# A change to a kernel

A Trainium2 kernel in raw Bass. Each change is traced through the code before it is run; then its result is given, and at the end why.

## The inputs

From the reference program:

~~~python
D_MODEL = 1024
BATCH = 1
SEQ = 2048
DEPTH = 1
DEC_BATCH = 8
DEC_SEQ = 1
PAST_LEN = 2048
PAGE_SIZE = 128
N_MIXERS = 4
W_GROUP = D_MODEL // N_MIXERS
D_MIX = N_MIXERS * W_GROUP
SC_WIDTH = 3
SSD_HEADS = 4
SSD_HEAD_DIM = W_GROUP // SSD_HEADS
SSD_GROUPS = 2
SSD_STATE = 128
SSD_CONV = 4
SSD_CHUNK = 128
SSD_CONV_DIM = W_GROUP + 2 * SSD_GROUPS * SSD_STATE
CF_WIDTH = 31
NSA_HEADS = 4
NSA_HEAD_DIM = W_GROUP // NSA_HEADS
CMP_STRIDE = 16
CMP_BLOCK = 2 * CMP_STRIDE
CMP_HIDDEN = 128
SEL_BLOCK = 64
SEL_TOPN = 16
SEL_LOCAL = 2
WINDOW = 512
Q_BLOCK = 128
KV_SLOTS = 4
NEG = -1e30
EPS = 1e-6
SPLITS = (W_GROUP, W_GROUP, W_GROUP, W_GROUP,
          W_GROUP, SSD_CONV_DIM, SSD_HEADS,
          2 * W_GROUP, W_GROUP,
          W_GROUP, 6 * NSA_HEAD_DIM, W_GROUP, 3 * NSA_HEADS)
D_IN = sum(SPLITS)
kernel_name = 'hymba_sconv_ssd_conformer_nsa_step'
~~~

The reference program's inputs, by name, type and shape:

~~~text
x_prompt: float32 [1, 2048, 1024]
x_sample: float32 [8, 1, 1024]
cache_kv: float32 [1, 160, 128, 4, 64]
cache_win: float32 [1, 8, 512, 2, 64]
state_sconv: float32 [1, 8, 2, 256]
state_ssm_conv: float32 [1, 8, 3, 768]
state_ssm: float32 [1, 8, 4, 64, 128]
state_cconv: float32 [1, 8, 30, 256]
page_table: int32 [8, 16]
c_prompt: float32 [1, 1024]
c_sample: float32 [8, 1024]
norm_g: float32 [1, 1024]
w_ada: float32 [1, 1024, 3072]
b_ada: float32 [1, 3072]
w_in: float32 [1, 1024, 3728]
w_out: float32 [1, 1024, 1024]
sc_w: float32 [1, 3, 256]
ssd_conv_w: float32 [1, 4, 768]
ssd_conv_b: float32 [1, 768]
ssd_dt_bias: float32 [1, 4]
ssd_A_log: float32 [1, 4]
ssd_D: float32 [1, 4]
ssd_norm_g: float32 [1, 256]
cf_w: float32 [1, 31, 256]
cf_b: float32 [1, 256]
cf_ln_g: float32 [1, 256]
cf_ln_b: float32 [1, 256]
q_g: float32 [1, 64]
k_g: float32 [1, 3, 64]
cmp_pe: float32 [1, 2, 32, 64]
cmp_w1: float32 [1, 2, 32, 64, 128]
cmp_b1: float32 [1, 2, 128]
cmp_w2: float32 [1, 2, 128, 64]
cmp_b2: float32 [1, 2, 64]
~~~

## The kernel

This version passes the check below. Parts that the changes do not touch are left out, as marked.

~~~python
from contextlib import ExitStack
import concourse.bass as bass
from concourse import mybir
F32 = mybir.dt.float32
I32 = mybir.dt.int32
ALU = mybir.AluOpType
ACT = mybir.ActivationFunctionType
AX = mybir.AxisListType
P = 128
D = 1024
KT = D // P
W = 256
T = 2048
NC = T // P
NS = 8
TT = T + NS
GT = 512
# ... lines 18 to 21 left out
H, HD = 4, 64
PAST = 2048
PAGES = PAST // P
NCMP = T // 16 - 1
NBLK = T // 64
# ... lines 27 to 29 left out
SCALE = HD ** -0.5
# ... lines 31 to 41 left out
PA_ROWS, PB_ROWS, PC_ROWS = 5, 38, 4
PA = 0
PB = PA + 6 * PA_ROWS
PC = PB + 2 * PB_ROWS
PEND = PC + 8 * PC_ROWS
B_SC, B_CF, B_CFB, B_LNG, B_LNB, B_SSDG = 0, 3, 34, 35, 36, 37
# ... lines 48 to 52 left out
    def link(ins):
        count[0] += 1
        ins.then_inc(sem, 1)
        eng.wait_ge(sem, count[0])
    return link
def stage_prepare(nc, k, sem):
    NV = NS + 1
    WB = 512
    NB = 3 * D // WB
    NW = 3
    with ExitStack() as ctx:
        def sb(name, shape, dt=F32):
            return ctx.enter_context(nc.sbuf_tensor(name, shape, dt))
# ... lines 66 to 96 left out
        def _(act):
            sc = k.io["sc_w"][0], k.io["cf_w"][0]
# ... lines 99 to 111 left out
        def _(pool):
# ... lines 113 to 118 left out
            one = k.ones[:, :]
# ... lines 120 to 192 left out
        def _(dve):
# ... lines 194 to 203 left out
            pc = k.par[:, PC:PEND].rearrange("p (n r) -> p n r", r=PC_ROWS)
# ... lines 205 to 219 left out
def stage_norm(nc, k, sem):
    NX = 3
    with ExitStack() as ctx:
        def sb(name, shape, dt=F32):
            return ctx.enter_context(nc.sbuf_tensor(name, shape, dt))
# ... lines 225 to 232 left out
        rows = [P] * NC + [NS]
        @block.sync
        def _(sp):
            for t in range(NC + 1):
                if t >= NX:
                    sp.wait_ge(xn_done, t - NX + 1)
                src = k.io["x_prompt"][0, t * P:(t + 1) * P, :] if t < NC else k.io["x_sample"][:, 0, :]
                sp.dma_start(x_in[0:rows[t], t % NX, :], src).then_inc(x_in0[t % NX], 16)
        @block.scalar
        def _(act):
            def head(t):
# ... lines 244 to 247 left out
                nc.scalar.activation(junk[0:r, :], x_in[0:r, t % NX, :], ACT.Square,
                                     accum_out=stat[0:r, t, 0:1]).then_inc(sq_done, 1)
# ... lines 250 to 272 left out
        def _(dve):
# ... lines 274 to 294 left out
            for half in range(2):
                src = k.ps[:, 2 * (NC % 2) + half, 0:4 * NS].rearrange("p (k n) -> p k n", n=NS)
# ... lines 297 to 316 left out
def stage_ssd_inputs(nc, k, sem):
    cols = [COL_XBC + P * j for j in range(6)] + [COL_Z, COL_Z + P]
    NJ = 6
    with ExitStack() as ctx:
        def sb(name, shape, dt=F32):
            return ctx.enter_context(nc.sbuf_tensor(name, shape, dt))
# ... lines 323 to 429 left out
def stage_ssd(nc, k, sem):
    NT = (NC + 1) * SH
    with ExitStack() as ctx:
        def sb(name, shape, dt=F32):
            return ctx.enter_context(nc.sbuf_tensor(name, shape, dt))
# ... lines 435 to 480 left out
        def _(act):
# ... lines 482 to 485 left out
            nc.scalar.activation(a_neg[:, :], a_neg[:, :], ACT.Exp).then_inc(dt_a, 1)
# ... lines 487 to 489 left out
            nc.scalar.activation(da_exp[:, :], da[0:NS, NC * SH:NT], ACT.Exp).then_inc(dt_a, 1)
            for c in range(NC):
# ... lines 492 to 494 left out
                nc.scalar.copy(b_tm[:, c % 2].rearrange("p g s -> p (g s)"), btp[:, 0:2 * P]).then_inc(bt, 1)
# ... lines 496 to 498 left out
                nc.scalar.activation(dec[:, c % 2].rearrange("p h l -> p (h l)"), log_ps, ACT.Exp).then_inc(expd, 1)
                nc.scalar.activation(grow[:, c % 2].rearrange("p h l -> p (h l)"), grow_ps, ACT.Exp).then_inc(expg, 1)
# ... lines 501 to 562 left out
        def _(dve):
# ... lines 564 to 567 left out
            v.tensor_tensor(dt3, dt3, bias_b[:, :].rearrange("p (o h) -> p o h", o=1).broadcast_to([P, NC + 1, SH]), ALU.add).then_inc(dt_v, 1)
# ... lines 569 to 583 left out
            v.tensor_tensor(da3, dt3, a_neg[:, :].rearrange("p (o h) -> p o h", o=1).broadcast_to([P, NC + 1, SH]), ALU.mult).then_inc(dt_v, 1)
            dve.wait_ge(dt_v, 3)
            def steps(c):
                if c:
                    dve.wait_ge(logs, c)
                v.tensor_tensor(aU[:, :, :], k.upper[:, :].rearrange("p (o l) -> p o l", o=1).broadcast_to([P, SH, P]),
                                da3[:, c, :].rearrange("p (h o) -> p h o", o=1).broadcast_to([P, SH, P]), ALU.mult).then_inc(au, 1)
            def inputs(c):
                dve.wait_ge(tr, c + 1)
                v.tensor_tensor(xdt[:, c % 2], tp[:, 0:2 * P].rearrange("p (h s) -> p h s", h=SH),
                                k.dt[:, c * SH:(c + 1) * SH].rearrange("p (h o) -> p h o", o=1).broadcast_to([P, SH, SP]), ALU.mult).then_inc(xd, 1)
# ... lines 595 to 675 left out
        last = m.matmul(out, k.ones[:, :], src[j], start=(j == 0), stop=(j == 1))
# ... lines 677 to 721 left out
def stage_convs(nc, k, sem):
# ... lines 723 to 733 left out
    with ExitStack() as ctx:
        def sb(name, shape, dt=F32):
            return ctx.enter_context(nc.sbuf_tensor(name, shape, dt))
# ... lines 737 to 756 left out
        def _(sp):
            st = k.io["state_cconv"][0].rearrange("(a s) r c -> (s r) a c", a=2)
            sp.dma_start(prev_rows[:, :, :], st).then_inc(prev_in, 16)
# ... lines 760 to 770 left out
        def _(pe):
# ... lines 772 to 779 left out
            def free(eng, u):
                eng.wait_ge(evac, u + 1)
# ... lines 782 to 789 left out
        def _(act):
            nu = 0
            nb = 0
            for i, (kind, j, y0) in enumerate(kinds):
# ... lines 794 to 797 left out
                for g in range(U):
# ... lines 799 to 801 left out
                    src = k.ps[:, u % 8, 0:n]
# ... lines 803 to 820 left out
        def _(dve):
# ... lines 822 to 869 left out
            v.tensor_copy(outa[:, :], k.ps[0:2 + NS, 1, 0:W]).then_inc(tails_cp, 1)
def stage_conformer_norm(nc, k, sem):
    with ExitStack() as ctx:
# ... lines 873 to 891 left out
        def _(act):
# ... lines 893 to 902 left out
            for j in range(2):
                b = PB + j * PB_ROWS
                nc.scalar.activation(acc[:, j, :], acc[:, j, :], ACT.Silu, bias=k.par[:, b + B_LNB:b + B_LNB + 1],
                                     scale=k.par[:, b + B_LNG:b + B_LNG + 1]).then_inc(swished, 1)
# ... lines 907 to 929 left out
def stage_token_major(nc, k, sem):
    parts = [(0, 384), (384, TM)]
    with ExitStack() as ctx:
        def sb(name, shape, dt=F32):
            return ctx.enter_context(nc.sbuf_tensor(name, shape, dt))
# ... lines 935 to 944 left out
        def _(sp):
            for h in range(H):
                sp.dma_start(gains[:, h, :], k.io["q_g"].broadcast_to([P, HD])).then_inc(g_in, 16)
            for i in range(2):
                sp.dma_start(gains[:, H + i, :], k.io["k_g"][0, 1 + i:2 + i, :].broadcast_to([P, HD])).then_inc(g_in, 16)
# ... lines 950 to 956 left out
            rows = k.io["kv_p"][0].rearrange("t p s d -> p t (s d)")
            sp.dma_start(rows, k.tm[:, 0:NC, W:W + 256]).then_inc(stored, 16)
            sp.dma_start(k.io["win_p"][0, 0].rearrange("(t p) s d -> p t (s d)", p=P), k.tm[:, NC - 4:NC, 512:640]).then_inc(stored, 16)
            sp.dma_start(k.io["kv_s"][0, :, 0].rearrange("n s d -> n (s d)"), k.tm[0:NS, NC, W:W + 256]).then_inc(stored, 16)
            sp.dma_start(k.io["win_s"][0, :, 511].rearrange("n s d -> n (s d)"), k.tm[0:NS, NC, 512:640]).then_inc(stored, 16)
# ... lines 962 to 976 left out
        def _(act):
            act.wait_ge(mem, 1)
            for i, (c0, c1) in enumerate(parts):
                for t in range(N1):
# ... lines 981 to 983 left out
                    nc.scalar.copy(k.tm[0:r, t, c0:c1], k.ps[0:r, u % 4, 0:c1 - c0]).then_inc(evac, 1)
# ... lines 985 to 991 left out
        def _(dve):
            v = nc.vector
            link = chain(dve, link_s)
            v.memset(k.tm[:, NC, :], 0.0).then_inc(mem, 1)
# ... lines 996 to 1011 left out
            for t in range(N1):
                dve.wait_ge(evac, N1 + t + 1)
                kk = k.tm[:, t, 384:640].rearrange("p (i d) -> p i d", d=2 * HD)[:, :, 0:HD]
# ... lines 1015 to 1018 left out
            for i in range(2):
                c = 384 + 2 * HD * i
                kk = k.tm[:, :, c:c + HD]
                link(v.tensor_tensor(kk, kk, ss_k[:, :, i:i + 1].broadcast_to([P, N1, HD]), ALU.mult))
                g = gains[:, H + i:H + i + 1, :].broadcast_to([P, N1, HD])
                v.tensor_tensor(kk, kk, g, ALU.mult).then_inc(rows_done, 1)
def stage_compress(nc, k, sem):
    NQ = 1 + NS
    NB = 3
    PAIRS = T // 2
    with ExitStack() as ctx:
        def sb(name, shape, dt=F32):
            return ctx.enter_context(nc.sbuf_tensor(name, shape, dt))
# ... lines 1032 to 1034 left out
        table = sb("table", [1, NS * PAGES], I32)
# ... lines 1036 to 1046 left out
        st = sb("kc_st", [P, 3, NQ])
# ... lines 1048 to 1050 left out
        page_in = [[sem(f"k_page_in{b}_{e}") for e in ("sp", "pool")] for b in range(NB)]
        block = ctx.enter_context(nc.Block())
        M = NCMP
# ... lines 1054 to 1056 left out
        def fetch(eng, half):
            eng.wait_ge(z["table_in"], 16)
            for u in range(4 * NS):
                if u >= NB:
                    eng.wait_ge(z["ktr"], KB + 4 + u - NB + 1)
                for pair in range(2):
                    at = 4 * u + 2 * pair + half
                    i = eng.value_load(table[0:1, at:at + 1], min_val=0, max_val=k.n_pool - 1)
                    eng.dma_start(page[half * HD:(half + 1) * HD, u % NB, pair],
                                  k.io["cache_kv"][0, bass.DynSlice(i, 1), :, 0:2, :].rearrange("o (p t) s d -> (o p) t (s d)", t=2)
                                  ).then_inc(page_in[u % NB][half], 16)
        @block.sync
        def _(sp):
            sp.dma_start(table[:, :], k.io["page_table"].rearrange("n g -> (n g)").rearrange("(o m) -> o m", o=1)).then_inc(z["table_in"], 16)
            for i in range(2):
# ... lines 1072 to 1074 left out
                sp.dma_start(b2[:, i, :], k.io["cmp_b2"][0, i:i + 1, :].broadcast_to([P, HD])).then_inc(z["par_in"], 16)
                sp.dma_start(staging[stage_rows[i], :], k.extra_dram[i]).then_inc(z["blk_in"], 16)
            sp.dma_start(b1_rows[:, :], k.io["cmp_b1"][0]).then_inc(z["par_in"], 16)
            sp.dma_start(w2[:, :, :], k.io["cmp_w2"][0].rearrange("i f d -> f i d")).then_inc(z["par_in"], 16)
            sp.dma_start(kg[:, :], k.io["k_g"][0, 0:1, :].broadcast_to([P, HD])).then_inc(z["par_in"], 16)
# ... lines 1080 to 1084 left out
        def _(pe):
            m = nc.tensor
            for e in range(KB):
                if e >= 2:
                    pe.wait_ge(z["kcp"], e - 1)
# ... lines 1090 to 1092 left out
                last.then_inc(z["ktr"], 1)
            pe.wait_ge(z["kcp"], KB)
            def raw_transposes(q):
                for b4 in range(4):
                    e = q * 4 + b4
                    if q:
                        u = e - 4
                        for landed in page_in[u % NB]:
                            pe.wait_ge(landed, 32 * (u // NB + 1))
# ... lines 1102 to 1104 left out
                    for n in range(4):
                        if q == 0:
                            src = k.tm[:, 4 * b4 + n, W:W + P]
                        else:
                            src = page[:, u % NB, n % 2, n // 2, :]
                        last = m.transpose(bank[:, n * P:(n + 1) * P], src, k.ident[:, :])
                    last.then_inc(z["ktr"], 1)
# ... lines 1112 to 1147 left out
        def raw_copy(copy, q, b4):
            bank, c = k.ps[:, 3 + b4 % 2, :], slice(b4 * 256, (b4 + 1) * 256)
            for i in range(2):
                for t in range(2):
                    src = slice(t * 256, (t + 1) * 256) if q else slice(t, GT, 2)
# ... lines 1153 to 1155 left out
        def _(act):
            def hids(q):
# ... lines 1158 to 1160 left out
                for i in range(2):
                    nc.scalar.activation(hid[:, q % 2, i, 0:M], k.ps[:, 1 + q % 2, i * P:i * P + M], ACT.Silu, bias=bias1[:, i:i + 1]).then_inc(z["hidd"], 1)
            for q in range(NQ):
                for b4 in range(1, 4, 2):
                    e = q * 4 + b4
                    act.wait_ge(z["ktr"], KB + e + 1)
# ... lines 1167 to 1171 left out
                    raw_copy(nc.scalar.copy, q, b4).then_inc(z["rcp"], 1)
# ... lines 1173 to 1178 left out
            nc.scalar.activation(st[0:M, 2, :], st[0:M, 1, :], ACT.Sqrt).then_inc(z["root"], 1)
# ... lines 1180 to 1187 left out
        def _(dve):
            v = nc.vector
            link = chain(dve, z["link"])
            for e in range(KB):
                dve.wait_ge(z["ktr"], e + 1)
# ... lines 1193 to 1195 left out
                v.tensor_tensor(lo, b, hi.bitcast(F32), ALU.subtract).then_inc(z["kcp"], 1)
            def raw_copies(q):
                for b4 in range(0, 4, 2):
                    e = q * 4 + b4
                    dve.wait_ge(z["ktr"], KB + e + 1)
# ... lines 1201 to 1204 left out
                    raw_copy(v.tensor_copy, q, b4).then_inc(z["rcp"], 1)
# ... lines 1206 to 1209 left out
            dve.wait_ge(z["blk_in"], 32)
            for i, kk in enumerate(k.keys):
                for n, size in ((0, NBLK), (NBLK, 2)):
                    r = slice(HD + n, HD + n + size)
                    src = slice(stage_rows[i].start + n, stage_rows[i].start + n + size)
# ... lines 1215 to 1228 left out
            v.reciprocal(st[0:M, 1, :], st[0:M, 1, :]).then_inc(z["root_in"], 1)
# ... lines 1230 to 1238 left out
def stage_choice(nc, k, sem):
    M = NCMP
    with ExitStack() as ctx:
        def sb(name, shape, dt=F32):
            return ctx.enter_context(nc.sbuf_tensor(name, shape, dt))
# ... lines 1244 to 1246 left out
        imp, m8 = sb("imp", [P, NC, NBLK]), sb("m8", [P, NC, 16])
# ... lines 1248 to 1252 left out
        def _(pe):
# ... lines 1254 to 1260 left out
            def scores(b):
                pe.wait_ge(z["q_cp"], b + 1)
                if b >= 2:
                    pe.wait_ge(z["masked"], b - 1)
                for h in range(H):
                    last = m.matmul(k.ps[:, 2 + b % 2, h * P:h * P + M], qf[:, b % 2, h, :], k.kcT[:, 0, 0:M], start=True, stop=True)
                last.then_inc(z["sc_done"], 1)
# ... lines 1268 to 1285 left out
            pe.wait_ge(z["chosen"], 1)
# ... lines 1287 to 1290 left out
        def _(act):
            def queries(b):
# ... lines 1293 to 1295 left out
                nc.scalar.copy(qf[:, b % 2].rearrange("d h q -> d (h q)"), k.ps[0:HD, b % 2, :]).then_inc(z["q_cp"], 1)
            def exps(b):
                act.wait_ge(z["masked"], b + 1)
                for h in range(H):
                    last = nc.scalar.activation(cs[:, b % 2, h, 0:M], cs[:, b % 2, h, 0:M], ACT.Exp, scale=SCALE,
                                                bias=mx[:, b % 2, h:h + 1], accum_out=mx[:, b % 2, 8 + h:9 + h])
                last.then_inc(z["exp_done"], 1)
            def probs(b):
# ... lines 1304 to 1306 left out
                nc.scalar.copy(pcT[0:M, b % 2].rearrange("p h q -> p (h q)"), k.ps[0:M, 4 + b % 2, :]).then_inc(z["p_cp"], 1)
            def share(b):
# ... lines 1309 to 1319 left out
        def _(dve):
# ... lines 1321 to 1327 left out
            def mask(b):
# ... lines 1329 to 1335 left out
                v.tensor_scalar(mx[:, b % 2, 0:4], mx[:, b % 2, 0:4], -1e20, -SCALE, ALU.max, ALU.mult).then_inc(z["masked"], 1)
            def normalise(b):
# ... lines 1338 to 1342 left out
                v.tensor_tensor(c, c, r.rearrange("p (h o) -> p h o", o=1).broadcast_to([P, H, M]), ALU.mult).then_inc(z["probs"], 1)
# ... lines 1344 to 1349 left out
            def at(o):
# ... lines 1351 to 1372 left out
            v.tensor_scalar(e, rest[:, :, :], -2e38, NEG, ALU.is_gt, ALU.mult).then_inc(z["chosen"], 1)
            dve.wait_ge(z["bias_tr"], 1)
            v.tensor_copy(k.biasT[HD:HD + NBLK, :], k.ps[0:NBLK, 0:4, :].rearrange("p b n -> p (b n)"))
def stage_attention(nc, k, sem):
    LAG, NST, NPT = 2, 3, 3
# ... lines 1378 to 1387 left out
    for qb in range(NC):
        mine = tiles_of(qb)
        units = units_of(qb + 1) if qb + 1 < NC else []
        first, last, ready = (1, len(mine) - 4, len(mine) - 2) if len(mine) >= 6 else (0, len(mine) - 1, len(mine) - 1)
        done = 0
        for n, (kind, t) in enumerate(mine):
# ... lines 1394 to 1396 left out
            if i >= LAG and tiles[i - LAG][4]:
                b, kind = tiles[i - LAG][0:2]
# ... lines 1399 to 1412 left out
    with ExitStack() as ctx:
        def sb(name, shape, dt=F32):
            return ctx.enter_context(nc.sbuf_tensor(name, shape, dt))
# ... lines 1416 to 1433 left out
        def _(pe):
# ... lines 1435 to 1437 left out
            def scores(i):
                qb, kind, t, first, _ = tiles[i]
                if i >= NST:
                    pe.wait_ge(z["exp_done"], i - NST + 1)
                if first and kind == "sel":
                    pe.wait_ge(z["misc_rd"], misc_at["shift", qb])
                hi, lo = k.keys[0 if kind == "sel" else 1]
                R = HD + NBLK + 2
                c, bank = slice(t * P, (t + 1) * P), k.ps[:, i % NST, :]
                low = kind == "win" and t == qb - 4
                m.matmul(bank, hi[0:R, c], qhi[0:R, qb % 2, :], start=True, stop=False)
                m.matmul(bank, hi[0:R, c], qlo[0:R, qb % 2, :], start=False, stop=False)
                last = m.matmul(bank, lo[0:R, c], qhi[0:R, qb % 2, :], start=False, stop=not (low or t == qb))
                if low or t == qb:
                    last = m.matmul(bank, id_b[:, :], (lowT_b if low else upper_b)[:, :], start=False, stop=True)
                last.then_inc(z["st_done"], 1)
            def values(i):
                if i < 0:
                    return
                qb, kind, t, first, end = tiles[i]
                b = 0 if kind == "sel" else 1
                pe.wait_ge(z["exp_done"], i + 1)
                if first and qb:
                    pe.wait_ge(z["evac_" + kind], qb)
# ... lines 1462 to 1515 left out
        def _(act):
            act.wait_ge(z["ready"], 6)
            for what, n in order:
                if what == "tile":
# ... lines 1520 to 1522 left out
                    nc.scalar.activation(pT[:, n % NPT].rearrange("p h q -> p (h q)"), k.ps[:, n % NST, :], ACT.Exp,
                                         scale=SCALE).then_inc(z["exp_done"], 1)
                elif what in ("evac_sel", "evac_win"):
# ... lines 1526 to 1529 left out
                    nc.scalar.copy(oT[:, b, :], k.ps[0:VW, 5 + b, :]).then_inc(z[what], 1)
                elif what == "q":
                    act.wait_ge(z["misc_wr"], misc_at["q", n])
                    nc.scalar.copy(qhi[HD:HD + NBLK, n % 2, :].rearrange("b (h q) -> b h q", h=H),
                                   k.biasT[HD:HD + NBLK, n * P:(n + 1) * P].rearrange("p (o q) -> p o q", o=1).broadcast_to([NBLK, H, P])
                                   ).then_inc(z["bias_in"], 1)
        @block.vector
        def _(dve):
# ... lines 1538 to 1540 left out
            v.memset(qlo[HD:HD + NBLK, :, :].bitcast(F32), 0.0)
# ... lines 1542 to 1548 left out
            def misc(step, qb):
                bank = k.ps[:, MISC, :]
                if step == "shift":
                    ns, nw = (qb + 4) // 4, (qb - max(0, qb - 4) + 4) // 4
                    for b, n in ((0, ns), (1, nw)):
                        last = v.tensor_reduce(shift[:, :, b], part_max[:, b, :, 0:n], AX.X, ALU.max)
# ... lines 1555 to 1557 left out
                if step == "q":
                    r = slice(0, HD)
                    link(v.tensor_copy(qhi[r, qb % 2, :], bank[r, :]))
                    ins = v.tensor_tensor(qlo[r, qb % 2, :], bank[r, :], qhi[r, qb % 2, :].bitcast(F32), ALU.subtract)
                elif step == "shift":
                    r = slice(HD + NBLK, HD + NBLK + 2)
                    link(v.tensor_copy(qhi[r, qb % 2, :], bank[0:2, :]))
                    ins = v.tensor_tensor(qlo[r, qb % 2, :], bank[0:2, :], qhi[r, qb % 2, :].bitcast(F32), ALU.subtract)
                elif step in ("part_sel", "part_win"):
                    b = 0 if step == "part_sel" else 1
                    o = bank[:, 0:H * VW].rearrange("p (h d) -> p h d", d=VW)
                    gates = k.tm[:, qb, 640:652].rearrange("p (h b) -> p h b", b=3)[:, :, 1 + b]
                    link(v.reciprocal(wgt[:, b, :], o[:, :, HD]))
                    link(v.tensor_tensor(wgt[:, b, :], wgt[:, b, :], gates, ALU.mult))
                    ins = v.tensor_tensor(o_part[:, b, :].rearrange("p (h d) -> p h d", d=HD), o[:, :, 0:HD],
                                          wgt[:, b, :].rearrange("p (h o) -> p h o", o=1).broadcast_to([P, H, HD]), ALU.mult)
                else:
                    y = [k.yT[6 + j][:, qb * P:(qb + 1) * P] for j in range(2)]
                    link(v.tensor_tensor(y[0], bank[:, 0:P], y[0], ALU.mult))
                    ins = v.tensor_tensor(y[1], bank[:, P:2 * P], y[1], ALU.mult)
                ins.then_inc(z["misc_rd"], 1)
                if step in ("part_sel", "part_win"):
                    dve.wait_ge(z["misc_rd"], misc_at[step, qb])
                    t = o_tm[:, qb % 2, :]
                    if b == 0:
                        link(v.tensor_tensor(t, k.tm[:, qb, W:2 * W], o_part[:, 0, :], ALU.add))
                    else:
                        v.tensor_tensor(t, t, o_part[:, 1, :], ALU.add).then_inc(z["summed"], 1)
            for what, n in order:
                if what in MISC_STEPS:
                    misc(what, n)
                elif what[0] == "max":
                    _, kind, h, a, b, col = what
                    i = count["mu"]
                    count["mu"] += 1
                    dve.wait_ge(z["mu_done"], i + 1)
                    c = part_max[:, 0 if kind == "sel" else 1, h, col:col + 1]
                    v.tensor_reduce(c, k.ps[:, 3 + i % 2, 0:(b - a) * P], AX.X, ALU.max).then_inc(z["mu_read"], 1)
                    if kind == "sel" and h == H - 1 and b == n + 1:
                        dve.wait_ge(z["mu_read"], i + 1)
def choose_blocks(link, v, score, spare, out, m8, chosen):
    link(v.max(m8[:, 0:8], score))
    link(v.match_replace(spare, m8[:, 0:8], score, -3e38))
    link(v.max(m8[:, 8:16], spare))
    link(v.match_replace(out, m8[:, 8:16], spare, -3e38))
    v.tensor_scalar(score, out, -2e38, NEG, ALU.is_gt, ALU.mult).then_inc(chosen, 1)
def stage_sample_attention(nc, k, sem):
    M, Q = NCMP, NS * H
    GW = 4
# ... lines 1607 to 1616 stand in the diff
            size = 1
            for n in shape[1:]:
                size *= n
            used[0] += size
            t = small[0:shape[0], used[0] - size:used[0]]
            if len(shape) == 2:
# ... lines 1623 to 1629 stand in the diff
        snew = sb("snew", [P, 2, Q])
        scT, pc, pcT = sb("scT", [P, Q]), sb("pc_s", [Q, P]), sb("pcT_s", [P, Q])
# ... lines 1632 to 1676 stand in the diff
            link = chain(pool, z["pick"])
# ... lines 1678 to 1688 stand in the diff
                last = m.transpose(k.ps[0:HD, 6, (H + i) * NS:(H + i + 1) * NS], k.tm[0:NS, NC, c:c + HD], k.ident[0:NS, 0:NS])
            last.then_inc(z["tr0"], 1)
            pe.wait_ge(z["gm"], 1)
            m.matmul(k.ps[0:HD, 7, 0:96], one[0:NS, 0:HD], gd[:, :, :].rearrange("a n g -> a (n g)"), start=True, stop=True).then_inc(z["tr0"], 1)
            pe.wait_ge(z["cp0"], 2)
            for n in range(NS):
                last = m.matmul(k.ps[0:M, 5, n * H:(n + 1) * H], k.kcT[0:HD, 1 + n, 0:M], qT[0:HD, n, :], start=True, stop=True)
            last.then_inc(z["cs_"], 1)
            pe.wait_ge(z["sn"], 1)
            pe.wait_ge(z["gcp"], 1)
            m.matmul(k.ps[:, 7, 0:2 * Q], one[0:HD, :], prod[:, :, :].rearrange("d b q -> d (b q)"), start=True, stop=True).then_inc(z["snc"], 1)
            pe.wait_ge(z["csc"], 1)
            m.transpose(k.ps[0:Q, 6, 0:M], scT[0:M, :], k.ident[0:M, 0:M]).then_inc(z["cst"], 1)
            pe.wait_ge(z["nrm"], 1)
            pe.wait_ge(z["pick"], 3)
            m.matmul(k.ps[0:NS, 5, 0:M], pick8[:, :], pc[:, 0:M], start=True, stop=True)
            m.transpose(k.ps[0:M, 6, 0:Q], pc[:, 0:M], k.ident[0:Q, 0:Q]).then_inc(z["pp"], 1)
            pe.wait_ge(z["pcc"], 1)
# ... lines 1707 to 1772 stand in the diff
            dve.wait_ge(z["cp0"], 2)
            for b in range(2):
                kn = newT[:, 2 * b, :].rearrange("d (n o) -> d n o", o=1).broadcast_to([HD, NS, H])
                last = v.tensor_tensor(prod[:, b, :].rearrange("d (n h) -> d n h", h=H), qT[0:HD, :, :], kn, ALU.mult)
            last.then_inc(z["sn"], 1)
            dve.wait_ge(z["tr0"], 2)
            v.tensor_copy(gts[:, :, :].rearrange("d n g -> d (n g)"), k.ps[0:HD, 7, 0:96]).then_inc(z["gcp"], 1)
            dve.wait_ge(z["cs_"], 1)
            v.tensor_copy(scT[0:M, :], k.ps[0:M, 5, 0:Q]).then_inc(z["csc"], 1)
            dve.wait_ge(z["snc"], 1)
            v.tensor_copy(snew[:, :, :].rearrange("p b q -> p (b q)"), k.ps[:, 7, 0:2 * Q])
# ... lines 1784 to 1789 stand in the diff
            dve.wait_ge(z["pp"], 1)
            v.tensor_copy(pcT[0:M, :], k.ps[0:M, 6, 0:Q]).then_inc(z["pcc"], 1)
            link(v.tensor_copy(pg[:, 1:1 + M], k.ps[0:NS, 5, 0:M]))
            def at(o):
                return pg[:, 1 + o:1 + o + 4 * (NBLK - 1) + 1:4]
            b = sc[:, 0, 0:NBLK]
            link(v.scalar_tensor_tensor(out=b, in0=at(-1), scalar=0.5, in1=at(0), op0=ALU.mult, op1=ALU.add))
            link(v.tensor_tensor(b, b, at(1), ALU.add))
            link(v.tensor_tensor(b, b, at(2), ALU.add))
            link(v.scalar_tensor_tensor(out=b, in0=at(3), scalar=0.5, in1=b, op0=ALU.mult, op1=ALU.add))
# ... lines 1800 to 1832 stand in the diff
                link(v.tensor_tensor(ob3, pnew[0:HD, :].rearrange("d (n h) -> d n h", h=H), vn, ALU.mult))
                link(v.tensor_tensor(o_b[:, :], k.ps[0:HD, 7, 0:Q], o_b[:, :], ALU.add))
                link(v.tensor_tensor(l_b[:, :], k.ps[0:HD, 5, 0:Q], pnew[0:HD, :], ALU.add))
                link(v.reciprocal(l_b[:, :], l_b[:, :]))
                link(v.tensor_tensor(o_b[:, :], o_b[:, :], l_b[:, :], ALU.mult))
# ... lines 1838 to 1847 stand in the diff
                last = v.tensor_copy(o_ch[r, h // 2, :], o3[:, :, h])
            last.then_inc(z["och"], 1)
            dve.wait_ge(z["och"], 1)
            for j in range(2):
                y = k.yT[6 + j][:, T:TT]
                v.tensor_tensor(y, y, o_ch[:, j, :], ALU.mult)
def stage_output(nc, k, sem):
    FR = mybir.dt.float32r
    NR = 3
    ROW = {0: 2, 1: 3, 2: 0, 3: 1, 4: 4, 5: 5, 6: 6, 7: 7}
    with ExitStack() as ctx:
        def sb(name, shape, dt=FR):
            return ctx.enter_context(nc.sbuf_tensor(name, shape, dt))
        w_hi, w_lo = sb("w_out_hi", [P, KT, D]), sb("w_out_lo", [P, KT, D])
        y_hi, y_lo = sb("y_hi", [P, 2, KT, P]), sb("y_lo", [P, 2, KT, P])
        w_raw, x_in, y_out = (k.tm[:, :, :].rearrange("p t c -> p (t c)")[:, n * NR * D:(n + 1) * NR * D].rearrange("p (b c) -> p b c", b=NR)
                              for n in range(3))
        names = "w_hi_done w_split y_hi_done y_split mm gated added".split()
        z = {n: sem("o_" + n) for n in names}
        w_in = [sem(f"o_w{i}") for i in range(NR)]
        x_r = [sem(f"o_x{i}") for i in range(NR)]
        out_r = [sem(f"o_stored{i}") for i in range(NR)]
        block = ctx.enter_context(nc.Block())
        rows = [P] * NC + [NS]
        split = ((k.y_ssd, 0, 2), (k.xbc, 2, KT))
        @block.sync
        def _(sp):
            def load_x(t):
                src = k.io["x_prompt"][0, t * P:(t + 1) * P, :] if t < NC else k.io["x_sample"][:, 0, :]
                sp.dma_start(x_in[0:rows[t], t % NR, :], src).then_inc(x_r[t % NR], 16)
            for i in range(KT):
                if i >= NR:
                    sp.wait_ge(z["w_split"], i - NR + 1)
                sp.dma_start(w_raw[:, i % NR, :], k.io["w_out"][0, ROW[i] * P:(ROW[i] + 1) * P, :]).then_inc(w_in[i % NR], 16)
            for t in range(NR):
                load_x(t)
            for t in range(NC + 1):
                sp.wait_ge(z["added"], t + 1)
                dst = k.io["y_prompt"][0, t * P:(t + 1) * P, :] if t < NC else k.io["y_sample"][:, 0, :]
                sp.dma_start(dst, y_out[0:rows[t], t % NR, :]).then_inc(out_r[t % NR], 16)
# ... lines 1888 to 1892 left out
        def _(act):
            def hi_y(t):
                if t >= 2:
                    act.wait_ge(z["mm"], t - 1)
                r = rows[t]
                for src, a, b in split:
                    last = nc.scalar.copy(y_hi[:, t % 2, a:b, 0:r], src[:, 0:b - a, t * P:t * P + r])
                last.then_inc(z["y_hi_done"], 1)
            hi_y(0)
            for i in range(KT):
                act.wait_ge(w_in[i % NR], 16 * (i // NR + 1))
                nc.scalar.copy(w_hi[:, i, :], w_raw[:, i % NR, :]).then_inc(z["w_hi_done"], 1)
# ... lines 1905 to 1907 left out
        def _(pe):
            m = nc.tensor
            for t in range(NC + 1):
                r = rows[t]
# ... lines 1912 to 1914 left out
                for half in range(2):
                    bank, c = k.ps[0:r, 2 * (t % 2) + half, :], slice(half * 512, (half + 1) * 512)
# ... lines 1917 to 1925 left out
        def _(dve):
            v = nc.vector
            def lo_y(t):
                dve.wait_ge(z["y_hi_done"], t + 1)
                r = rows[t]
                for src, a, b in split:
                    last = v.tensor_tensor(y_lo[:, t % 2, a:b, 0:r], src[:, 0:b - a, t * P:t * P + r],
# ... lines 1933 to 1935 left out
            for i in range(KT):
                dve.wait_ge(z["w_hi_done"], i + 1)
                v.tensor_tensor(w_lo[:, i, :], w_raw[:, i % NR, :], w_hi[:, i, :].bitcast(F32), ALU.subtract).then_inc(z["w_split"], 1)
            for t in range(NC + 1):
# ... lines 1940 to 1946 left out
                gate = k.gate_p if t < NC else k.gate_s
                banks = k.ps[0:r, 2 * (t % 2):2 * (t % 2) + 2, :].rearrange("p b n -> p (b n)")
                v.tensor_tensor(out, banks, gate[0:r, :], ALU.mult).then_inc(z["gated"], 1)
# ... lines 1950 to 1960 left out
def build(nc, k):
    with ExitStack() as ctx:
        def sb(name, shape):
            return ctx.enter_context(nc.sbuf_tensor(name, shape, F32))
# ... lines 1965 to 1968 left out
            def sem(name):
                if name in stores:
                    return stores[name]
                own.append(nc.alloc_semaphore(name))
                return own[-1]
# ... lines 1974 to 1976 left out
        k.ps = ctx.enter_context(nc.psum_tensor("ps", [P, 8, GT], F32))
        k.scores_ps = k.ps[:, 0:4, :].rearrange("p b n -> p (b n)")
        k.ones, k.ident, k.upper, k.below, k.causal, k.win_low = (
            sb(name, [P, P]) for name in ("ones", "ident", "upper", "below", "causal", "win_low"))
# ... lines 1981 to 1985 left out
        k.shift, k.scale = sb("shift", [P, KT, NS + 1]), sb("scale", [P, KT, NS + 1])
# ... lines 1987 to 1999 left out
        k.extra_dram = nc.dram_tensor("extra_rows", (2, NBLK + 2, T), F32, kind="Internal").ap()
# ... lines 2001 to 2005 left out
        with nc.sbuf_tensor("conf", [P, 2, TT], F32) as conf:
# ... lines 2007 to 2010 left out
        def right(name, shape, until=ctx):
            return until.enter_context(nc.sbuf_tensor(name, shape, F32, side="right"))
        k.tm = right("tm", [P, NC + 1, TM])
# ... lines 2014 to 2016 left out
        with ExitStack() as held:
            k.keys = [[held.enter_context(nc.sbuf_tensor(f"keys_{b}_{part}", [P, T], mybir.dt.float32r)) for part in ("hi", "lo")]
# ... lines 2019 to 2044 left out
~~~

## The check

Each version is built for the chip and then run in the instruction-level simulator with its race detector on. The run must end, and the outputs must be finite and agree with the reference within bounds. A version can fail by a data race, a semaphore race, a deadlock, NaN or inf, wrong values, a read of memory that it has not written, or a refusal by the build. The simulator fills memory that was never written with NaN and refuses most reads of bytes that still belong to an earlier tile. The race detector takes semaphore waits and drains, with what follows from them, as order. Queue order serves between TensorE's matmuls and transposes, except in the row-tile case below; on another engine it does not order a compute instruction's write after an earlier compute instruction's read, whatever the distance. It also counts as data races, when nothing orders them, two engines on one PSUM bank and 32-partition quadrant, reads included; two matmuls from different row tiles of one tiling mode into one bank and quadrant; and two Pool instructions in which different Q7 cores both read or both write the same 16 partitions, the cores being counted from each operand's start partition. A wait on an engine's compute instruction covers its earlier compute instructions. Most reads of SBUF or PSUM bytes last written under another tensor's name are refused, padding included.

## Change 1, to the kernel above

~~~diff
--- before.py
+++ after.py
@@ -1607,10 +1607,10 @@
     with ExitStack() as ctx:
         def sb(name, shape, dt=F32):
             return ctx.enter_context(nc.sbuf_tensor(name, shape, dt))
-        kT = sb("kT_s", [P, T])
         pages = sb("pages_s", [P, NS, PAGES, P])
+        products = sb("products", [P, 2, PAGES, HD])
+        table = sb("table2", [1, NS * PAGES], I32)
         win = k.tm[:, 0:8, :].rearrange("p t c -> p (t c)")[:, 0:NS * GW * P].rearrange("p (n g c) -> p n g c", n=NS, g=GW)
-        table = sb("table2", [1, NS * PAGES], I32)
         small = k.tm[:, 8:NC, :].rearrange("p t c -> p (t c)")
         used = [0]
         def sb(name, shape):
@@ -1623,7 +1623,8 @@
                 return t
             dims = " ".join("abc"[:len(shape) - 1])
             return t.rearrange(f"p ({dims}) -> p {dims}", **dict(zip("abc", shape[1:])))
-        qT = sb("qT_s", [P, NS, H])
+        qT = sb("qT_s", [HD, NS, H])
+        qd = products[0:NS].rearrange("p a g d -> p (a g d)").rearrange("p (n c) -> p n c", n=NS)
         newT = sb("newT_s", [HD, 4, NS])
         gd, gts = sb("gate_diag", [NS, NS, 12]), sb("gates_s", [HD, NS, 12])
         prod = sb("prod_s", [HD, 2, Q])
@@ -1632,45 +1633,48 @@
         pick8 = sb("pick8", [Q, NS])
         st = sb("st_s", [Q, 8])
         pg, sc, m8 = sb("pg_s", [NS, P + 4]), sb("sc_s", [NS, 3, NBLK + 1]), sb("m8_s", [NS, 16])
+        half = sb("half_s", [NS, 2, P])
+        bd = sb("bias_diag", [NS, 2, NS * PAGES])
         cmax = sb("cmax", [P, Q])
         dg = sb("dg_s", [Q, Q])
-        M_b, pnew = sb("M_b", [P, Q]), sb("pnew", [P, Q])
-        prob = sb("prob_s", [P, NS * PAGES * H])
+        M_b, pnew, psum_g = sb("M_b", [P, Q]), sb("pnew", [P, Q]), sb("psum_g", [P, Q])
+        S, Sw = sb("S_s", [P, NS * PAGES * H]), sb("Sw_s", [P, NS * GW * H])
         o_sum, o_b, l_b = sb("o_sum", [HD, Q]), sb("o_b", [HD, Q]), sb("l_b", [HD, Q])
         o_ch = sb("o_ch", [P, 2, NS])
-        names = ("table_in blk_in win_in pk tr0 cp0 gm gcp cs_ csc cst ex nrm pp pcc imp btr bcp oc sn snc ktr kcp skt scd rmx mt dgd mb sub exd2 "
-                 "av comb link osum och pick").split()
+        qb = sb("q_all", [P, NS, H, HD])
+        names = ("table_in win_in qdd qbc qb_cp tr0 cp0 gm gcp cs_ csc cst ex nrm pp pcc imp oc sn snc bdd bias wprod wred rmx mt dgd mb sub exd2 psd "
+                 "av comb link osum och pick halves").split()
         z = {n: sem("d_" + n) for n in names}
-        kin = [[sem(f"d_kin{n}"), sem(f"d_kin{n}p")] for n in range(NS)]
+        kin = [[sem(f"d_kin{n}_{e}") for e in ("sp", "act", "pool")] for n in range(NS)]
         block = ctx.enter_context(nc.Block())
-        S_ps, W_ps = k.ps[:, 0, :], k.ps[:, 1, :]
-        branches = (("sel", PAGES, 0), ("win", GW, 1))
-        def scalar_part(act):
-            act.wait_ge(z["ex"], 1)
-            nc.scalar.activation(pc[:, 0:M], k.ps[0:Q, 6, 0:M], ACT.Exp, scale=SCALE, bias=st[:, 1:2], accum_out=st[:, 2:3]).then_inc(z["ex"], 1)
-            for b, (kind, G, i) in enumerate(branches):
-                act.wait_ge(z["sub"], b + 1)
-                n = NS * G * H
-                nc.scalar.activation(prob[:, 0:n], prob[:, 0:n], ACT.Exp, scale=SCALE)
-                nc.scalar.activation(pnew[:, :], pnew[:, :], ACT.Exp, scale=SCALE).then_inc(z["exd2"], 1)
-        shares = ([g for g in range(PAGES) if g % 3 < 2], [g for g in range(PAGES) if g % 3 == 2])
-        def fetch(eng, parity):
+        branches = (("sel", PAGES, S), ("win", GW, Sw))
+        shares = ([g for g in range(PAGES) if g % 8 in (0, 2, 4)], [g for g in range(PAGES) if g % 8 in (1, 3, 5)],
+                  [g for g in range(PAGES) if g % 8 in (6, 7)])
+        def fetch(eng, which):
             eng.wait_ge(z["table_in"], 16)
-            for n, g in ((n, g) for n in range(NS) for g in shares[parity]):
+            for n, g in ((n, g) for n in range(NS) for g in shares[which]):
                 at = n * PAGES + g
                 i = eng.value_load(table[0:1, at:at + 1], min_val=0, max_val=k.n_pool - 1)
                 eng.dma_start(pages[:, n, g, :], k.io["cache_kv"][0, bass.DynSlice(i, 1), :, 2:4, :].rearrange("o p s d -> (o p) (s d)")
-                              ).then_inc(kin[n][parity], 16)
+                              ).then_inc(kin[n][which], 16)
         @block.sync
         def _(sp):
             sp.dma_start(table[:, :], k.io["page_table"].rearrange("n g -> (n g)").rearrange("(o m) -> o m", o=1)).then_inc(z["table_in"], 16)
             fetch(sp, 0)
         @block.scalar
         def _(act):
-            act.dma_start(kT[HD:HD + NBLK, :], k.extra_dram[0, 0:NBLK, :]).then_inc(z["blk_in"], 16)
             for n in range(NS):
                 act.dma_start(win[:, n], k.io["cache_win"][0, n].rearrange("(g p) s d -> p g (s d)", p=P)).then_inc(z["win_in"], 16)
-            scalar_part(act)
+            for c in range(4):
+                act.wait_ge(z["qbc"], c + 1)
+                nc.scalar.copy(qb[:, 2 * c:2 * c + 2].rearrange("p n h d -> p (n h d)"), k.ps[:, c, :]).then_inc(z["qb_cp"], 1)
+            fetch(act, 1)
+            act.wait_ge(z["ex"], 1)
+            nc.scalar.activation(pc[:, 0:M], k.ps[0:Q, 6, 0:M], ACT.Exp, scale=SCALE, bias=st[:, 1:2], accum_out=st[:, 2:3]).then_inc(z["ex"], 1)
+            for b, (kind, G, s) in enumerate(branches):
+                act.wait_ge(z["sub"], b + 1)
+                nc.scalar.activation(s[:, :], s[:, :], ACT.Exp, scale=SCALE)
+                nc.scalar.activation(pnew[:, :], pnew[:, :], ACT.Exp, scale=SCALE).then_inc(z["exd2"], 1)
         @block.gpsimd
         def _(pool):
             g = nc.gpsimd
@@ -1678,11 +1682,14 @@
             link(g.memset(pick8[:, :], 1.0))
             link(g.affine_select(out=pick8[:, :], in_=pick8[:, :], pattern=[[-4, NS]], compare_op=ALU.is_ge, fill=0.0, base=0, channel_multiplier=1))
             link(g.affine_select(out=pick8[:, :], in_=pick8[:, :], pattern=[[4, NS]], compare_op=ALU.is_ge, fill=0.0, base=3, channel_multiplier=-1))
-            fetch(pool, 1)
+            fetch(pool, 2)
         @block.tensor
         def _(pe):
             m = nc.tensor
             one = k.ones
+            pe.wait_ge(z["qdd"], 1)
+            for c in range(4):
+                m.matmul(k.ps[:, c, :], one[0:NS, :], qd[:, 2 * c:2 * c + 2, :].rearrange("a n c -> a (n c)"), start=True, stop=True).then_inc(z["qbc"], 1)
             for h in range(H):
                 m.transpose(k.ps[0:HD, 6, h * NS:(h + 1) * NS], k.tm[0:NS, NC, h * HD:(h + 1) * HD], k.ident[0:NS, 0:NS])
             for i, c in enumerate((384, 448, 512, 576)):
@@ -1707,66 +1714,39 @@
             for n in range(NS):
                 last = m.matmul(k.ps[0:HD, 6, n * H:(n + 1) * H], k.vc[0:M, 1 + n, :], pcT[0:M, n * H:(n + 1) * H], start=True, stop=True)
             last.then_inc(z["oc"], 1)
-            pe.wait_ge(z["imp"], 1)
-            m.transpose(k.ps[0:NBLK, 5, 0:NS], sc[:, 0, 0:NBLK], k.ident[0:NS, 0:NS]).then_inc(z["btr"], 1)
-            pe.wait_ge(z["bcp"], 1)
+            pe.wait_ge(z["bdd"], 1)
+            for a in range(2):
+                last = m.matmul(k.ps[:, 4, 0:NS * PAGES], half[:, a, :], bd[:, a, :], start=(a == 0), stop=(a == 1))
+            last.then_inc(z["bias"], 1)
             pe.wait_ge(z["osum"], 1)
-            def pool_max(b):
+            for b, (kind, G, s) in enumerate(branches):
+                v = pages[:, :, :, HD:P] if b == 0 else win[:, :, :, HD:P]
                 pe.wait_ge(z["rmx"], b + 1)
                 m.transpose(k.ps[0:Q, 5, 0:P], cmax[:, :], k.ident[:, :]).then_inc(z["mt"], 1)
                 pe.wait_ge(z["dgd"], b + 1)
                 m.matmul(k.ps[:, 6, 0:Q], one[0:Q, :], dg[:, :], start=True, stop=True).then_inc(z["mb"], 1)
-            def pool_values(b, G, v):
                 pe.wait_ge(z["exd2"], b + 1)
-                p4 = prob[:, 0:NS * G * H].rearrange("p (n g h) -> p n g h", n=NS, h=H)
-                for g in range(G):
-                    m.matmul(k.ps[0:HD, 5, 0:Q], one[:, 0:HD], p4[:, :, g, :], start=(g == 0), stop=(g == G - 1))
+                p4 = s[:, :].rearrange("p (n g h) -> p n g h", n=NS, h=H)
                 for n in range(NS):
                     for g in range(G):
-                        last = m.matmul(k.ps[0:HD, 7, n * H:(n + 1) * H], v[:, n, g, :], p4[:, n, g, :], start=(g == 0), stop=(g == G - 1))
-                last.then_inc(z["av"], 1)
-            NE = 4 * NS + NS
-            def keys(e):
-                if e < 4 * NS:
-                    n, b4 = divmod(e, 4)
-                    for landed, share in zip(kin[n], shares):
-                        pe.wait_ge(landed, 16 * len(share))
-                    src = [pages[:, n, 4 * b4 + t, 0:HD] for t in range(4)]
-                else:
-                    pe.wait_ge(z["win_in"], 16 * NS)
-                    src = [win[:, e - 4 * NS, t, 0:HD] for t in range(4)]
-                if e >= 2:
-                    pe.wait_ge(z["kcp"], e - 1)
-                for t in range(4):
-                    last = m.transpose(k.ps[0:HD, 3 + e % 2, t * P:(t + 1) * P], src[t], k.ident[:, :])
-                last.then_inc(z["ktr"], 1)
-            def scores(e):
-                pe.wait_ge(z["kcp"], e + 1)
-                sel = e < 4 * NS
-                rows = HD + NBLK if sel else HD
-                n = e // 4 if sel else e - 4 * NS
-                at = 4 * e if sel else 4 * n
-                for t in range(4):
-                    last = m.matmul((S_ps if sel else W_ps)[:, (at + t) * H:(at + t + 1) * H],
-                                    kT[0:rows, (e % 4) * 512 + t * P:(e % 4) * 512 + (t + 1) * P], qT[0:rows, n, :], start=True, stop=True)
-                last.then_inc(z["scd"], 1)
-            keys(0)
-            for e in range(NE):
-                if e + 1 < NE:
-                    keys(e + 1)
-                scores(e)
-            pool_max(0)
-            pool_values(0, PAGES, pages[:, :, :, HD:P])
-            pe.wait_ge(z["comb"], 1)
-            pool_max(1)
-            pool_values(1, GW, win[:, :, :, HD:P])
+                        m.matmul(k.ps[0:HD, 7, n * H:(n + 1) * H], v[:, n, g, :], p4[:, n, g, :], start=(g == 0), stop=(g == G - 1))
+                pe.wait_ge(z["psd"], b + 1)
+                m.matmul(k.ps[0:HD, 5, 0:Q], one[:, 0:HD], psum_g[:, :], start=True, stop=True).then_inc(z["av"], 1)
+                pe.wait_ge(z["comb"], b + 1)
         @block.vector
         def _(dve):
             v = nc.vector
             link = chain(dve, z["link"])
+            idq = k.ident[0:NS, 0:NS].rearrange("n (m o) -> n m o", o=1)
+            q8 = k.tm[0:NS, NC, 0:W].rearrange("n (o c) -> n o c", o=1).broadcast_to([NS, NS, W])
+            v.tensor_tensor(qd[:, :, :], q8, idq.broadcast_to([NS, NS, W]), ALU.mult).then_inc(z["qdd"], 1)
             link(v.memset(pg[:, :], 0.0))
+            for a in range(2):
+                v.memset(half[:, a, 0:HD], 1.0 - a)
+                last = v.memset(half[:, a, HD:P], float(a))
+            last.then_inc(z["halves"], 1)
             gate = k.tm[0:NS, NC, 640:652].rearrange("n (o g) -> n o g", o=1).broadcast_to([NS, NS, 12])
-            v.tensor_tensor(gd[:, :, :], gate, k.ident[0:NS, 0:NS].rearrange("n (m o) -> n m o", o=1).broadcast_to([NS, NS, 12]), ALU.mult).then_inc(z["gm"], 1)
+            v.tensor_tensor(gd[:, :, :], gate, idq.broadcast_to([NS, NS, 12]), ALU.mult).then_inc(z["gm"], 1)
             dve.wait_ge(z["tr0"], 1)
             v.tensor_copy(qT[0:HD, :, :].rearrange("d n h -> d h n"), k.ps[0:HD, 6, 0:Q].rearrange("d (h n) -> d h n", n=NS)).then_inc(z["cp0"], 1)
             v.tensor_copy(newT[:, :, :].rearrange("d i n -> d (i n)"), k.ps[0:HD, 6, Q:2 * Q]).then_inc(z["cp0"], 1)
@@ -1784,6 +1764,17 @@
             dve.wait_ge(z["cst"], 1)
             link(v.tensor_reduce(st[:, 0:1], k.ps[0:Q, 6, 0:M], AX.X, ALU.max))
             v.tensor_scalar(st[:, 1:2], st[:, 0:1], -SCALE, None, ALU.mult).then_inc(z["ex"], 1)
+            def scores(keys, s, G, n):
+                to = s[:, n * G * H:(n + 1) * G * H].rearrange("p (g h) -> p h g", h=H)
+                for h in range(0, H, 2):
+                    kk = keys[:, n, :, 0:HD].rearrange("p g (o d) -> p o g d", o=1).broadcast_to([P, 2, G, HD])
+                    qq = qb[:, n, h:h + 2, :].rearrange("p h (o d) -> p h o d", o=1).broadcast_to([P, 2, G, HD])
+                    link(v.tensor_tensor(products[:, :, 0:G, :], kk, qq, ALU.mult))
+                    link(v.tensor_reduce(to[:, h:h + 2, :], products[:, :, 0:G, :], AX.X, ALU.add))
+            dve.wait_ge(z["qb_cp"], 4)
+            dve.wait_ge(z["win_in"], 16 * NS)
+            for n in range(NS):
+                scores(win, Sw, GW, n)
             dve.wait_ge(z["ex"], 2)
             link(v.reciprocal(st[:, 3:4], st[:, 2:3]))
             v.tensor_scalar(pc[:, 0:M], pc[:, 0:M], st[:, 3:4], None, ALU.mult).then_inc(z["nrm"], 1)
@@ -1800,33 +1791,36 @@
             link(v.memset(sc[:, 0, 0:1], BIG))
             link(v.memset(sc[:, 0, NBLK - 1:NBLK + 1], BIG))
             choose_blocks(link, v, sc[:, 0, :], sc[:, 1, :], sc[:, 2, :], m8, z["imp"])
-            dve.wait_ge(z["btr"], 1)
-            v.tensor_copy(qT[HD:HD + NBLK, :, :], k.ps[0:NBLK, 5, 0:NS].rearrange("b (n o) -> b n o", o=1).broadcast_to([NBLK, NS, H])).then_inc(z["bcp"], 1)
+            dve.wait_ge(z["imp"], 1)
+            dve.wait_ge(z["halves"], 1)
+            for a in range(2):
+                chosen = sc[:, 0, a:NBLK:2].rearrange("n (o g) -> n o g", o=1).broadcast_to([NS, NS, PAGES])
+                last = v.tensor_tensor(bd[:, a, :].rearrange("n (m g) -> n m g", g=PAGES), chosen, idq.broadcast_to([NS, NS, PAGES]), ALU.mult)
+            last.then_inc(z["bdd"], 1)
             dve.wait_ge(z["oc"], 1)
             v.tensor_tensor(o_sum[:, :].rearrange("d (n h) -> d n h", h=H), k.ps[0:HD, 6, 0:Q].rearrange("d (n h) -> d n h", h=H),
                             gts[:, :, 0:12:3], ALU.mult).then_inc(z["osum"], 1)
-            dve.wait_ge(z["blk_in"], 16)
-            for e in range(4 * NS + NS):
-                dve.wait_ge(z["ktr"], e + 1)
-                if e >= 4:
-                    dve.wait_ge(z["scd"], e - 3)
-                v.tensor_copy(kT[0:HD, (e % 4) * 512:(e % 4 + 1) * 512], k.ps[0:HD, 3 + e % 2, :]).then_inc(z["kcp"], 1)
-            def softmax(b, G):
-                n = NS * G * H
-                s4 = (W_ps if b else S_ps)[:, 0:n].rearrange("p (n g h) -> p n g h", n=NS, h=H)
-                dve.wait_ge(z["scd"], 5 * NS)
+            dve.wait_ge(z["osum"], 1)
+            for n in range(NS):
+                for landed, share in zip(kin[n], shares):
+                    dve.wait_ge(landed, 16 * len(share))
+                scores(pages, S, PAGES, n)
+            dve.wait_ge(z["bias"], 1)
+            s3 = S[:, :].rearrange("p (a h) -> p a h", h=H)
+            link(v.tensor_tensor(s3, s3, k.ps[:, 4, 0:NS * PAGES].rearrange("p (a o) -> p a o", o=1).broadcast_to([P, NS * PAGES, H]), ALU.add))
+            for b, (kind, G, s) in enumerate(branches):
+                s4 = s[:, :].rearrange("p (n g h) -> p n g h", n=NS, h=H)
                 v.tensor_reduce(cmax[:, :].rearrange("p (n h) -> p n h", h=H), s4.rearrange("p n g h -> p n h g"), AX.X, ALU.max).then_inc(z["rmx"], 1)
                 dve.wait_ge(z["mt"], b + 1)
                 link(v.tensor_reduce(st[:, 4:5], k.ps[0:Q, 5, 0:P], AX.X, ALU.max))
                 v.tensor_scalar(dg[:, :], k.ident[0:Q, 0:Q], st[:, 4:5], None, ALU.mult).then_inc(z["dgd"], 1)
                 dve.wait_ge(z["mb"], b + 1)
                 link(v.tensor_tensor(M_b[:, :], k.ps[:, 6, 0:Q], snew[:, b, :], ALU.max))
-                mb = M_b[:, :].rearrange("p (n h) -> p n h", h=H)
-                p4 = prob[:, 0:n].rearrange("p (n g h) -> p n g h", n=NS, h=H)
-                for g in range(G):
-                    v.tensor_tensor(p4[:, :, g, :], s4[:, :, g, :], mb, ALU.subtract)
+                mb = M_b[:, :].rearrange("p (n o h) -> p n o h", n=NS, o=1).broadcast_to([P, NS, G, H])
+                v.tensor_tensor(s4, s4, mb, ALU.subtract)
                 v.tensor_tensor(pnew[:, :], snew[:, b, :], M_b[:, :], ALU.subtract).then_inc(z["sub"], 1)
-            def combine(b):
+                dve.wait_ge(z["exd2"], b + 1)
+                v.tensor_reduce(psum_g[:, :].rearrange("p (n h) -> p n h", h=H), s4.rearrange("p n g h -> p n h g"), AX.X, ALU.add).then_inc(z["psd"], 1)
                 dve.wait_ge(z["av"], b + 1)
                 vn = newT[:, 2 * b + 1, :].rearrange("d (n o) -> d n o", o=1).broadcast_to([HD, NS, H])
                 ob3 = o_b[:, :].rearrange("d (n h) -> d n h", h=H)
@@ -1838,10 +1832,6 @@
                 link(v.tensor_tensor(ob3, ob3, gts[:, :, 1 + b:12:3], ALU.mult))
                 v.tensor_tensor(o_sum[:, :], o_sum[:, :], o_b[:, :], ALU.add).then_inc(z["comb"], 1)
                 dve.wait_ge(z["comb"], b + 1)
-            softmax(0, PAGES)
-            combine(0)
-            softmax(1, GW)
-            combine(1)
             o3 = o_sum[:, :].rearrange("d (n h) -> d n h", h=H)
             for h in range(H):
                 r = slice((h % 2) * HD, (h % 2 + 1) * HD)
~~~

### Trace

1. The hunks in order.
- Hunk 1: `kT` [P,T] goes, `products` [P,2,16,64] comes, and `table` moves.
- Hunk 2: `qT` shrinks to HD rows, and `qd` is a view of `products[0:NS]`.
- Hunk 3: `half`, `bd`, `psum_g`, `S`, `Sw` and `qb` are cut from `small`. Semaphores change, `kin` has three per sequence, `shares` has three parts, and ACT gets q copies and `fetch(act, 1)`.
- Hunk 4: Pool fetches share 2. PE broadcasts q into banks 0 to 3.
- Hunk 5: PE loses the key transposes and score matmuls. It gains the bias matmul in bank 4 and a `psum_g` matmul in bank 5. DVE gains `qd` and `half`.
- Hunk 6: `scores` runs on DVE over `win`.
- Hunk 7: DVE builds `bd`, scores the pages, adds the bias and runs softmax per branch.
- Hunk 8: the separate softmax/combine calls go.

2. Does it fit? `kT` was 2048*4 = 8192 B per partition and `products` is 2*16*64*4 = 8192 B, so tensor space is unchanged. `small` is 8 rows of TM. Columns up to 652 are read, so it has at least 5216 floats. Its uses are: qT 32, newT 32, gd+gts 192, prod 64, snew 64, scT+pc+pcT 192, pick8 8, st 8, pg 132, sc 99, m8 16, half 256, bd 256, cmax 32, dg 32, M_b+pnew+psum_g 96, S 512, Sw 128, o_sum+o_b+l_b 96, o_ch 16, qb 2048. The sum is 4311, below 5216. `win` takes 4096 in rows 0 to 7, and row NC is separate from both.

3. q broadcast. `qd` is [8, 8, 256], 2048 floats, which is exactly a `products` row. It holds q[a]·δ(a,n). Matmul c has lhsT `one[0:NS, :]` and rhs 2*256 = 512 columns, one bank, giving q[n] on all 128 partitions. PE waits `qdd` 1. ACT waits `qbc` c+1 and reads bank c while PE can only be in bank c+1 or later. Copy 3 fills `qb[:, 6:8]`, so all of `qb` is written.

4. Can DVE overwrite `products` while PE still reads `qd`? The first product comes after `dve.wait_ge(z["qb_cp"], 4)`. That follows ACT's wait for `qbc` 4, hence all four matmuls, and the read is finished by then.

5. `scores`, run by hand. For win n=0, h=0, `kk` is [P,2,4,64] with a zero step on the head dimension, and `qq` is [P,2,4,64] with a zero step on g. The output is `products[:, :, 0:4, :]`. Are three free dimensions legal? The Trainium skill's DVE page gives tensor_tensor three 3-D patterns, and its SBUF page carries the partition count apart from the step/count pairs. Three free dimensions therefore fit. The reduction yields [P,2,4] into `to[:, 0:2, :]`, address n*16+g*4+h, which matches `(n g h)`. Page n=7, h=2 ends at 7*64+15*4+3 = 511, the last float of S. Every product and every reduction is wrapped in `link`, which waits on its own completion, so both read-after-write and reuse of `products` are ordered.

6. Data arrival. The shares are {0,2,4,8,10,12}, {1,3,5,9,11,13} and {6,7,14,15}, with 6+6+4 = 16 pages. The waits are 96, 96 and 64, each the full total of a semaphore fed by one queue. `win_in` waits 128 = 8*16. The removed PE waits on `kin` and `win_in` need replacements. PE reads page values only after `rmx` 1, which DVE increments after all its `kin` waits and after `win_in`. Both sources are thus covered.

7. Does ACT's fetch stall something? It waits only for `table_in`, sent by SP at once. Its q copies need PE and `qdd`, which is DVE's first instruction. DVE reaches the `ex` 2 wait having already incremented `ex` to 1, and ACT then supplies the second. `qb_cp` 4 needs nothing from `ex`. No cycle forms.

8. Bias. `half[:, 0]` is 1 on partitions 0 to 63 and 0 above, and `half[:, 1]` is the reverse. `sc[:, 0, a:32:2]` gives 16 blocks 2g+a, exactly the halves of page g. The two matmuls accumulate in bank 4 with start on a=0 and stop on a=1. Each result is 0 or -1e30, the same unscaled quantity previously carried by the extra rows of `qT`. DVE waits `imp` and `halves` before building `bd`; PE waits `bdd`; DVE waits `bias`. Bank 4 has no other user. The addition has one PSUM input and 128*4 elements, and is linked.

9. Softmax, b=0. `cmax` is reduced from S. The later in-place `v.tensor_tensor(s4, s4, mb, ...)` writes what that reduction read on the same engine. Is that ordered? `dve.wait_ge(z["mt"], 1)` lies between, and PE produced `mt` after waiting `rmx` 1, so it is. ACT waits `sub` 1, writes S, and increments `exd2` on the `pnew` exp, which covers the earlier exp. DVE's `psum_g` reduction waits `exd2` 1, and PE also waits `exd2` 1; both only read S.

10. b=1 reuse. `cmax` was read before `mt` 1, `dg` before `mb` 1, and `psum_g` before `av` 1, all waited on by DVE. `M_b` was read by the subtractions. Their `sub` went through ACT to `exd2`, which DVE waited, so the new write is ordered. `pnew` is read in linked instructions.

11. Banks 5, 6, 7. The DVE read of bank 5 for `st[:, 4:5]` is linked before `dgd`, and PE's denominator write to bank 5 follows `dgd`. Bank 6 is read under a link after `mb`. ACT's exp from bank 6 has ended before `nrm`. Bank 7 and bank 5 are read after `av`, and `comb` b+1 holds PE back from the next branch. `av` sits on the last matmul; matmuls complete in order, so bank 7 is also covered. The first bank 5 transpose follows `osum` and `rmx` 1, later than the linked `pg` copy. New K=8 matmuls all start at partition 0, so no second row tile enters a bank.

12. Denominator and values. Summing over g first and then over partitions equals the former 16 matmuls. Values use columns HD:P in both branches. `half`, `bd`, `qb`, S and Sw are all fully written before use. Everything in `small` is under the name `tm`, and `qd` is under `products`. Input starts are partition 0 throughout the new DVE instructions. Semaphores rise by about nine: 38 names against 37, and 24 `kin` against 16. Nothing printed suggests the count nears the limit.

13. Weighing. No fault turned up. The riskiest new access is DVE's repeated use of `products`, first as `qd`; `dve.wait_ge(z["qb_cp"], 4)` and the links close it. The next is PE's reading of pages without its own DMA wait, closed by `rmx`. What remains is builder behaviour for the four-dimensional operands and for `value_load` on ACT. The forecast is that the version passes.

Verdict before the run: it passes the check (chance of passing: 86 in 100).

### Result

The version passed the check. It also gave the right result on a Trainium2 chip.

## Why change 1 passed

A near version was refused by the build:

~~~text
AssertionError: ran out of SBUF while allocating tensor prod4 (dt.float32[128, 4, 16, 64]); need 16384B, have 10848B (base=167232, top=178080)
  line 2015, in build: run(stage_sample_attention)
  line 1964, in run: stage(nc, k, sem)
  line 1611, in stage_sample_attention: prod4 = sb("prod4", [P, H, PAGES, HD])
  line 1609, in sb: return ctx.enter_context(nc.sbuf_tensor(name, shape, dt))
~~~

From that version to this one:

~~~diff
--- before.py
+++ after.py
@@ -1609,7 +1609,5 @@
             return ctx.enter_context(nc.sbuf_tensor(name, shape, dt))
         pages = sb("pages_s", [P, NS, PAGES, P])
-        prod4 = sb("prod4", [P, H, PAGES, HD])
-        qb = sb("q_all", [P, NS, H, HD])
-        prodw = prod4[:, :, 0:GW, :]
+        products = sb("products", [P, 2, PAGES, HD])
         table = sb("table2", [1, NS * PAGES], I32)
         win = k.tm[:, 0:8, :].rearrange("p t c -> p (t c)")[:, 0:NS * GW * P].rearrange("p (n g c) -> p n g c", n=NS, g=GW)
@@ -1627,5 +1625,5 @@
             return t.rearrange(f"p ({dims}) -> p {dims}", **dict(zip("abc", shape[1:])))
         qT = sb("qT_s", [HD, NS, H])
-        qd = sb("q_diag", [NS, NS, W])
+        qd = products[0:NS].rearrange("p a g d -> p (a g d)").rearrange("p (n c) -> p n c", n=NS)
         newT = sb("newT_s", [HD, 4, NS])
         gd, gts = sb("gate_diag", [NS, NS, 12]), sb("gates_s", [HD, NS, 12])
@@ -1644,4 +1642,5 @@
         o_sum, o_b, l_b = sb("o_sum", [HD, Q]), sb("o_b", [HD, Q]), sb("l_b", [HD, Q])
         o_ch = sb("o_ch", [P, 2, NS])
+        qb = sb("q_all", [P, NS, H, HD])
         names = ("table_in win_in qdd qbc qb_cp tr0 cp0 gm gcp cs_ csc cst ex nrm pp pcc imp oc sn snc bdd bias wprod wred rmx mt dgd mb sub exd2 psd "
                  "av comb link osum och pick halves").split()
@@ -1766,14 +1765,15 @@
             link(v.tensor_reduce(st[:, 0:1], k.ps[0:Q, 6, 0:M], AX.X, ALU.max))
             v.tensor_scalar(st[:, 1:2], st[:, 0:1], -SCALE, None, ALU.mult).then_inc(z["ex"], 1)
-            def scores(keys, products, s, G, n):
-                kk = keys[:, n, :, 0:HD].rearrange("p g (o d) -> p o g d", o=1).broadcast_to([P, H, G, HD])
-                qq = qb[:, n, :, :].rearrange("p h (o d) -> p h o d", o=1).broadcast_to([P, H, G, HD])
-                link(v.tensor_tensor(products[:, :, :, :], kk, qq, ALU.mult))
+            def scores(keys, s, G, n):
                 to = s[:, n * G * H:(n + 1) * G * H].rearrange("p (g h) -> p h g", h=H)
-                link(v.tensor_reduce(to, products[:, :, :, :], AX.X, ALU.add))
+                for h in range(0, H, 2):
+                    kk = keys[:, n, :, 0:HD].rearrange("p g (o d) -> p o g d", o=1).broadcast_to([P, 2, G, HD])
+                    qq = qb[:, n, h:h + 2, :].rearrange("p h (o d) -> p h o d", o=1).broadcast_to([P, 2, G, HD])
+                    link(v.tensor_tensor(products[:, :, 0:G, :], kk, qq, ALU.mult))
+                    link(v.tensor_reduce(to[:, h:h + 2, :], products[:, :, 0:G, :], AX.X, ALU.add))
             dve.wait_ge(z["qb_cp"], 4)
             dve.wait_ge(z["win_in"], 16 * NS)
             for n in range(NS):
-                scores(win, prodw, Sw, GW, n)
+                scores(win, Sw, GW, n)
             dve.wait_ge(z["ex"], 2)
             link(v.reciprocal(st[:, 3:4], st[:, 2:3]))
@@ -1805,5 +1805,5 @@
                 for landed, share in zip(kin[n], shares):
                     dve.wait_ge(landed, 16 * len(share))
-                scores(pages, prod4, S, PAGES, n)
+                scores(pages, S, PAGES, n)
             dve.wait_ge(z["bias"], 1)
             s3 = S[:, :].rearrange("p (a h) -> p a h", h=H)
~~~

In this stage the tight place is SBUF after `pages`. The near version asked there for `prod4 = sb("prod4", [P, H, PAGES, HD])`, which is 4*16*64*4 = 16384 B per partition. The message gives 178080 - 167232 = 10848 B free, so the builder refused. The rule comes from the message and the arithmetic. `qb`, another 8192 B, was declared after it under the same `sb`.

The passing line `products = sb("products", [P, 2, PAGES, HD])` takes 8192 B, the size of the removed `kT`. It leaves 2656 B, and `table` needs 512 B of that. `qb` moves into `small`, and `qd` becomes a view of `products`.

The price is reuse. `scores` runs two heads per trip over one buffer, and the first product already overwrites part of `qd`. Each `tensor_tensor` and `tensor_reduce` is wrapped in `link`, which waits for its own completion. `dve.wait_ge(z["qb_cp"], 4)` comes after ACT's waits on `qbc`, so all four PE reads of `qd` have ended. Page arrival is covered on DVE by waits of 96, 96 and 64, and on PE through `rmx`.

The near version's run shows only the space refusal; the reuse without these waits was not run.

The trace in hindsight. The forecast was right. Step 2 decided the space and steps 4 and 5 the reuse. Recounted: `kT` 8192 B against `products` 8192 B; `small` 4311 floats of at least 5216; last index of S 511; shares 6+6+4 = 16; names 38 against 37, `kin` 24 against 16. One wording in step 8 is false: `half` has only NS = 8 partitions, and the ones of `half[:, 0]` stand in its columns 0 to 63, which the matmul turns into output partitions 0 to 63. Its conclusion on the page halves holds. The result settles the doubts left open in step 13: the build accepts the operands with three free dimensions, and `value_load` works on ACT. Step 2 used a lower bound for TM, whose value is not printed.

To carry over. When a change replaces a large buffer and reuses its successor for two purposes, add up bytes per partition against what it replaces, then find the wait that places the last read of the first use before the first write of the second.
